# A change to a kernel

A Trainium2 kernel in Tile for eight cores. Each change is traced through the code before it is run; then its result is given, and at the end why.

## The inputs

From the reference program:

~~~python
D_MODEL = 1024
BATCH = 1
SEQ = 512
DEPTH = 1
HEAD_DIM = 64
ROPE_DIM = HEAD_DIM // 4
ROPE_THETA = 500000.0
DIFF_HEADS = 4
DIFF_V_DIM = 2 * HEAD_DIM
NSA_HEADS = 8
NSA_KV_HEADS = 2
NSA_GROUP = NSA_HEADS // NSA_KV_HEADS
N_BRANCH = 3
CMP_BLOCK = 32
CMP_STRIDE = 16
CMP_HIDDEN = 4 * HEAD_DIM
SEL_BLOCK = 64
SEL_TOP_N = 16
WINDOW = 512
D_FF = 2816
Q_BLOCK = 128
SEL_Q_CHUNK = 64
MIX_WIDTH = DIFF_HEADS * DIFF_V_DIM + NSA_HEADS * HEAD_DIM
IN_SIZES = (DIFF_HEADS * 2 * HEAD_DIM, DIFF_HEADS * 2 * HEAD_DIM, DIFF_HEADS * DIFF_V_DIM,
            NSA_HEADS * HEAD_DIM) + (NSA_KV_HEADS * HEAD_DIM,) * 6 + (NSA_HEADS * N_BRANCH,)
IN_WIDTH = sum(IN_SIZES)
EPS = 1e-6
NEG_INF = -1e30
FORCE_SCORE = 1e9
kernel_name = "hymba_diffattn_nsa_macaron_layer"
_drawn_inputs = setup_float32
def setup_float32(seed: int = 0) -> dict:
    key = jax.random.key(0)
    ks = jax.random.split(key, 26)
    f32 = jnp.float32
    L = DEPTH
    def w(k, shape, fan_in):
        return jax.random.normal(k, shape, f32) * fan_in ** -0.5
    def gain(k, n):
        return 1.0 + 0.1 * jax.random.normal(k, (L, n), f32)
    return {
        'x': jax.random.normal(ks[0], (BATCH, SEQ, D_MODEL), f32),
        'ff1_norm_pre': gain(ks[1], D_MODEL),
        'ff1_w_gate': w(ks[2], (L, D_MODEL, D_FF), D_MODEL),
        'ff1_w_up': w(ks[3], (L, D_MODEL, D_FF), D_MODEL),
        'ff1_w_down': w(ks[4], (L, D_FF, D_MODEL), D_FF),
        'ff1_norm_post': gain(ks[5], D_MODEL),
        'mix_norm_pre': gain(ks[6], D_MODEL),
        'w_in': w(ks[7], (L, D_MODEL, IN_WIDTH), D_MODEL),
        'lambda_q1': 0.1 * jax.random.normal(ks[8], (L, HEAD_DIM), f32),
        'lambda_k1': 0.1 * jax.random.normal(ks[9], (L, HEAD_DIM), f32),
        'lambda_q2': 0.1 * jax.random.normal(ks[10], (L, HEAD_DIM), f32),
        'lambda_k2': 0.1 * jax.random.normal(ks[11], (L, HEAD_DIM), f32),
        'diff_subln': gain(ks[12], DIFF_V_DIM),
        'cmp_pe_k': 0.1 * jax.random.normal(ks[13], (L, CMP_BLOCK, HEAD_DIM), f32),
        'cmp_k_w1': w(ks[14], (L, CMP_BLOCK * HEAD_DIM, CMP_HIDDEN), CMP_BLOCK * HEAD_DIM),
        'cmp_k_w2': w(ks[15], (L, CMP_HIDDEN, HEAD_DIM), CMP_HIDDEN),
        'cmp_pe_v': 0.1 * jax.random.normal(ks[16], (L, CMP_BLOCK, HEAD_DIM), f32),
        'cmp_v_w1': w(ks[17], (L, CMP_BLOCK * HEAD_DIM, CMP_HIDDEN), CMP_BLOCK * HEAD_DIM),
        'cmp_v_w2': w(ks[18], (L, CMP_HIDDEN, HEAD_DIM), CMP_HIDDEN),
        'w_out': w(ks[19], (L, MIX_WIDTH, D_MODEL), MIX_WIDTH),
        'mix_norm_post': gain(ks[20], D_MODEL),
        'ff2_norm_pre': gain(ks[21], D_MODEL),
        'ff2_w_gate': w(ks[22], (L, D_MODEL, D_FF), D_MODEL),
        'ff2_w_up': w(ks[23], (L, D_MODEL, D_FF), D_MODEL),
        'ff2_w_down': w(ks[24], (L, D_FF, D_MODEL), D_FF),
        'ff2_norm_post': gain(ks[25], D_MODEL),
    }
def setup_float32(seed=0):
    import zlib
    import numpy as np
    out = dict(_drawn_inputs(seed))
    spreads = {}
    factors = {'lambda_k1': 8.0, 'lambda_q2': 8.0, 'cmp_pe_k': 8.0}
    for name, (base, spread) in spreads.items():
        noise = np.random.default_rng([zlib.crc32(name.encode()), seed]).standard_normal(out[name].shape)
        drawn = base * np.exp(spread * noise) if base else spread * noise
        out[name] = jnp.asarray(drawn.astype(out[name].dtype))
    for name, factor in factors.items():
        out[name] = (out[name] * factor).astype(out[name].dtype)
    return out
def setup_inputs():
    return {k: jnp.asarray(v).astype(jnp.bfloat16) for k, v in setup_float32(0).items()}
~~~

## The kernel

This version passes the check below. Parts that the changes do not touch are left out, as marked.

~~~python
import math
import ml_dtypes
import numpy as np
import concourse.bass as bass
from concourse import mybir
BF = mybir.dt.bfloat16
F32 = mybir.dt.float32
ACT = mybir.ActivationFunctionType
ALU = mybir.AluOpType
AX = mybir.AxisListType
G = [list(range(8))]
NEG = -1e30
LAM_INIT = 0.8 - 0.6 * math.exp(-0.3 * 0)
SHARD4 = ("core_b", "hbm")
def input_shard_spec():
    return {
        "ff1_w_gate": (None, None, SHARD4),
        "ff1_w_up": (None, None, SHARD4),
        "ff1_w_down": (None, SHARD4, None),
        "ff2_w_gate": (None, None, SHARD4),
        "ff2_w_up": (None, None, SHARD4),
        "ff2_w_down": (None, SHARD4, None),
    }
def _consts():
    p = np.arange(128)
    tri_s = np.where(p[None, :] > p[:, None], NEG, 0.0)
    tri_t = np.where(p[:, None] > p[None, :], NEG, 0.0)
    perm = np.zeros((128, 128))
    for b in (0, 64):
        for i in range(8):
            perm[b + i + 8, b + i] = 1.0
            perm[b + i, b + i + 8] = 1.0
    pos = np.arange(512, dtype=np.float64)
    inv = 500000.0 ** (-np.arange(0, 16, 2, dtype=np.float64) / 16)
    ang = pos[None, :] * inv[:, None]
    c = np.ones((128, 512))
    s = np.zeros((128, 512))
    for b in (0, 64):
        c[b : b + 8] = np.cos(ang)
        c[b + 8 : b + 16] = np.cos(ang)
        s[b : b + 8] = -np.sin(ang)
        s[b + 8 : b + 16] = np.sin(ang)
    cm = np.zeros((128, 512))
    t = np.arange(512)
    for j in range(31):
        cm[j] = np.where(16 * j + 31 <= t, 0.0, NEG)
    cm[31] = np.where(t < 31, 0.0, NEG)
    cm[32:] = NEG
    big = np.concatenate([tri_s, tri_t, perm, c, s, cm], axis=1)
    return np.eye(128).astype(ml_dtypes.bfloat16), big.astype(ml_dtypes.bfloat16)
def kernel(tc, ins, outs):
    nc = tc.nc
    out = outs[0]
    sync, act, dve, pool, pe = nc.sync, nc.scalar, nc.vector, nc.gpsimd, nc.tensor
    ident_np, big_np = _consts()
    ident_d = nc.inline_tensor(ident_np, name="c_ident")
    big_d = nc.inline_tensor(big_np, name="c_big")
    with tc.sbuf_pool(name="sb", bufs=1) as sb, tc.psum_pool(name="ps", bufs=8) as pp:
        def T(shape, dt, name, tag=None, bufs=1):
            return sb.tile(shape, dt, name=name, tag=tag or name, bufs=bufs)
        p1cm = tc.sbuf_pool(name="p1", bufs=1)
        p1 = p1cm.__enter__()
        def T1(shape, dt, name):
            return p1.tile(shape, dt, name=name)
        def PS(name):
            return pp.tile([128, 512], F32, name=name, tag="ps")
        def after(ins_, dep, sync_=True):
            cls = mybir.DependencyClass.Sync if sync_ else mybir.DependencyClass.NoSync
            tc.add_manual_dep(
                ins_.ins, dep.ins.name, mybir.DependencyInfo(cls, mybir.DependencyReason.DATA), reason="order"
            )
        chain = []
        def load_late(dst, src, gate):
            d = sync.dma_start(out=dst, in_=src)
            after(d, gate)
            if len(chain) >= 3:
                after(d, chain[-3])
            chain.append(d)
        pid = sync.partition_id()
        half = pid // 4
        pidv = dve.partition_id()
        pidp = pe.partition_id()
        x = T1([128, 2, 1024], BF, "x")
        ident = T([128, 128], BF, "ident")
        xsrc = ins["x"][0]
        for t in range(2):
            sync.dma_start(out=x[:, t, :], in_=xsrc[bass.ds(half * 256 + t * 128, 128), :])
        act.dma_start(out=ident[:], in_=ident_d[:, :])
        gl0 = T([8, 128], BF, "gl0")
        act.dma_start(out=gl0[:], in_=ins["ff1_norm_pre"][0].rearrange("(k p) -> k p", p=128))
        CH = ((0, 256), (256, 384))
        def load_gu(pref, tile, last, dma, cb=None):
            for c0, n in CH:
                for j, nm in enumerate(("gate", "up")):
                    dma(
                        tile[:, :, j, c0 : c0 + n],
                        ins[f"{pref}_w_{nm}"][0].rearrange("(k p) f -> p k f", p=128)[:, :, c0 : c0 + n],
                    )
            for j, nm in enumerate(("gate", "up")):
                dma(
                    last[:, :, 64 * j : 64 * j + 64],
                    ins[f"{pref}_w_{nm}"][0].rearrange("(k p) f -> p k f", p=128)[:, :, 640:704],
                )
            if cb:
                cb()
        gu1 = T1([128, 8, 2, 640], BF, "gu1")
        gl1 = T1([128, 8, 128], BF, "gl1")
        gl = T([41, 128], BF, "gl")
        xo = T1([64, 1024], BF, "xo")
        def load_gl():
            for a in range(2):
                sync.dma_start(out=xo[32 * a : 32 * a + 32, :], in_=xsrc[bass.ds(pid * 32 + a * 256, 32), :])
        load_gu("ff1", gu1, gl1, lambda o_, i_: sync.dma_start(out=o_, in_=i_), load_gl)
        wd1 = T1([128, 6, 1024], BF, "wd1")
        w = ins["ff1_w_down"][0]
        sync.dma_start(out=wd1[:, 0:5, :], in_=w[0:640, :].rearrange("(i p) f -> p i f", p=128))
        sync.dma_start(out=wd1[64:128, 5, :], in_=w[640:704, :])
        big = T([128, 1920], BF, "big")
        tri_s, tri_t, perm = big[:, 0:128], big[:, 128:256], big[:, 256:384]
        ropec, ropes, cmask = big[:, 384:896], big[:, 896:1408], big[:, 1408:1920]
        wi = T([128, 8, 707], BF, "wi")
        hd = pid // 2
        wsrc = ins["w_in"][0].rearrange("(k p) f -> p k f", p=128)
        o = 0
        for off, n in (
            (1536 + pid * 64, 64),
            (pid * 64, 64),
            (512 + pid * 64, 64),
            (2048 + half * 64, 64),
            (2176 + half * 64, 64),
            (2304 + half * 64, 64),
            (2560 + half * 64, 64),
            (2432 + half * 64, 64),
            (2688 + half * 64, 64),
            (1024 + hd * 128, 128),
            (2816 + pid * 3, 3),
        ):
            sync.dma_start(out=wi[:, :, o : o + n], in_=wsrc[:, :, bass.ds(off, n)])
            o += n
        sync.dma_start(out=big[:], in_=big_d[:, :])
        w2 = T([128, 2, 2, 64], BF, "w2")
        per = T([32, 2, 64], BF, "per")
        for i, n in enumerate(("k", "v")):
            sync.dma_start(out=w2[:, i], in_=ins[f"cmp_{n}_w2"][0].rearrange("(h p) f -> p h f", p=128))
            sync.dma_start(out=per[:, i, :], in_=ins[f"cmp_pe_{n}"][0])
        lamv = T([128, 4, 64], BF, "lamv")
        for i, n in enumerate(("lambda_q1", "lambda_k1", "lambda_q2", "lambda_k2")):
            sync.dma_start(out=lamv[:, i, :], in_=ins[n][:, :].broadcast_to([128, 64]))
        w1 = T([128, 32, 256], BF, "w1")
        wo = T([128, 8, 1024], BF, "wo")
        def load_w1(i, h, gate):
            n = "kv"[i]
            load_late(
                w1[64 * i : 64 * i + 64, 16 * h : 16 * h + 16],
                ins[f"cmp_{n}_w1"][0][1024 * h : 1024 * h + 1024, :].rearrange("(q d) f -> d q f", d=64),
                gate,
            )
        dummy = T([128, 514], BF, "dummy")
        dve.memset(dummy[:], 0.0)
        def warm(n, gate, nm):
            p = PS(f"warm_{nm}")
            for i in range(n):
                d = dummy[:, bass.ds(pidp // 4, 512)] if nm == "a" and i == 0 else dummy[:, 0:512]
                mm = pe.matmul(p[:], lhsT=dummy[:, 0:128], rhs=d, start=(i == 0), stop=(i == n - 1))
                if i == 0 and gate is not None:
                    after(mm, gate)
        mhalf = T([128, 2], F32, "mhalf")
        pool.memset(mhalf[:], -0.5)
        eps = T([128, 1], F32, "eps")
        pool.memset(eps[:], 1e-6)
        gps = PS("gps")
        pe.matmul(gps[:, 0:8], lhsT=gl0[:], rhs=ident[0:8, 0:8], start=True, stop=True)
        warm(9, None, "s")
        gT0 = T([128, 8], F32, "gT0")
        dve.tensor_copy(gT0[:], gps[:, 0:8])
        ss = T([128, 2], F32, "ss")
        act.activation(eps[:], eps[:], ACT.Copy)
        junk = T1([128, 1024], BF, "junk")
        junk2 = T1([128, 1024], BF, "junk2")
        act.activation(junk[:], x[:, 0, :], ACT.Square, accum_out=ss[:, 0:1])
        ssb = T([128, 2], F32, "ssb")
        dve.scalar_tensor_tensor(
            junk2[:, 0:512], x[:, 1, 0:512], 1.0, x[:, 1, 0:512], op0=ALU.mult, op1=ALU.mult, accum_out=ssb[:, 0:1]
        )
        act.activation(junk2[:, 512:1024], x[:, 1, 512:1024], ACT.Square, accum_out=ssb[:, 1:2])
        dve.tensor_tensor(ss[:, 1:2], ssb[:, 0:1], ssb[:, 1:2], op=ALU.add)
        ms0 = T([128, 2], F32, "ms0")
        dve.tensor_scalar(ms0[:], ss[:], 1.0 / 1024, 1e-6, op0=ALU.mult, op1=ALU.add)
        r0 = T([128, 2], F32, "r0")
        r0op = pool.tensor_tensor(r0[:], ms0[:], mhalf[:], op=ALU.pow)
        ones = T([128, 128], BF, "ones")
        after(pool.memset(ones[:], 1.0), r0op, False)
        onesD = T([128, 128], BF, "onesD")
        after(pool.memset(onesD[:], 1.0 / 1024), r0op, False)
        onesV = T([128, 128], BF, "onesV")
        after(pool.memset(onesV[:], 1.0 / 128), r0op, False)
        dg0 = T1([128, 2, 128], BF, "dg0")
        for t in range(2):
            dve.tensor_scalar(dg0[:, t, :], ident[:], r0[:, t : t + 1], None, op0=ALU.mult)
        xT = T1([128, 8, 256], BF, "xT")
        for k2 in range(4):
            p = PS(f"xt{k2}")
            for kk in range(2):
                k = 2 * k2 + kk
                for t in range(2):
                    pe.matmul(
# ... lines 207 to 218 left out
        after(pool.dma_start(out=gl[40:41, :], in_=ins["diff_subln"][:, :]), r0op, False)
        def ffn(gu, gul, wd, rhs_of, pl, nm, mid, on_chunk, early=0):
            actT = pl.tile([128, 6, 256], BF, name=f"actT{nm}")
            sg = pl.tile([128, 6, 256], BF, name=f"sg{nm}")
# ... lines 223 to 263 left out
            def reduce_chunk(c):
                hp = PS(f"hps{nm}{c}")
                hv = hp[:, 0:128].rearrange("p (f a i) -> p f a i", f=2, a=2)
                gv = gots[c][:].rearrange("p (a j) f i -> p j a f i", a=2)
                for a in range(2):
                    for j in range(4):
                        mm = pe.matmul(hv[:, :, a, :], lhsT=ident[:], rhs=gv[:, j, a], start=(j == 0), stop=(j == 3))
                        if a == 0 and j == 0:
                            after(mm, dn_last[0], False)
                return on_chunk(c, hp, mm)
            for c in range(4):
                part = pl.tile([128, 8, 2, 32], BF, name=f"part{nm}{c}")
                got = pl.tile([128, 8, 2, 32], BF, name=f"got{nm}{c}")
                for kk in range(2):
# ... lines 278 to 296 left out
                    else:
                        dve.tensor_copy(dst, src)
                with tc.collective(replica_groups=G, shared_outs=[got[:]], sems=1, stream=f"rs{c}") as cc:
                    inc = cc.remote_dma_broadcast_einops(
                        got[:].rearrange("p r f i -> p r (f i)"),
                        part[:].rearrange("p r f i -> p r (f i)"),
                        remote_sem=cc.sems[0],
                        rearrange="R p s f -> s p R f",
                    )
                    cc.wait_inc(cc.sems[0], inc, acquire=[got[:]])
                gots.append(got)
            stats = [reduce_chunk(0), reduce_chunk(1)]
            stats[0]()
            stats.append(reduce_chunk(2))
            stats[1]()
            stats[2]()
            reduce_chunk(3)()
        class Norm:
            def __init__(self, nm, gain, g2, gx2, gnext, resid, xg):
                self.nm, self.gain, self.g2, self.gx2 = nm, gain, g2, gx2
                self.gnext, self.resid, self.xg = gnext, resid, xg
                self.q = T([128, 8, 2, 64], BF, f"q_{nm}", tag="nq")
                self.hg = T([128, 8, 64], BF, f"hg_{nm}", tag="hg")
                self.hgg = T([128, 8, 64], BF, f"hgg_{nm}", tag="hgg")
# ... lines 321 to 332 left out
                def stats():
                    for f in range(2 * c, 2 * c + 2):
                        pe.matmul(
                            self.st2[:, 0:64], lhsT=self.g2[:, f, :], rhs=q[:, f, 0], start=(f == 0), stop=(f == 7)
                        )
                        pe.matmul(
                            self.st[:, 0:128],
                            lhsT=onesD[:],
                            rhs=q[:, f].rearrange("p s i -> p (s i)"),
                            start=(f == 0),
                            stop=(f == 7),
                        )
                return stats
            def finish(self, sxx):
# ... lines 347 to 362 left out
                B = [T([128, 4, 64], F32, f"B_{nm}{h}", tag=f"nB{h}") for h in range(2)]
# ... lines 364 to 370 left out
                for h in range(2):
# ... lines 372 to 374 left out
                    after(yl, yp, False)
                    ev = T([128, 8, 256], BF, f"ev_{nm}{h}", tag=f"ev{h}")
                    with tc.collective(replica_groups=G, shared_outs=[ev[:]], sems=1, stream=f"ag{nm}{h}") as cc:
                        inc = cc.remote_dma_broadcast_einops(
                            ev[:],
                            yn[:].rearrange("p f i -> p (f i)"),
                            remote_sem=cc.sems[0],
                            repeat="R p f -> S p R f",
                        )
                        cc.wait_inc(cc.sems[0], inc, acquire=[ev[:]])
                    evs.append(ev[:].rearrange("p r (f a i) -> p f a r i", f=4, a=2))
                y = T([128, 8, 64], F32, f"y_{nm}")
                y_ = dve.tensor_tensor(y[:], self.hg[:], bc(r, 8), op=ALU.mult)
# ... lines 388 to 391 left out
        M = {}
# ... lines 393 to 410 left out
            def gain_bc(idx, fac, name):
                t = T([128, 8, 64], BF, name)
                op_ = dve.tensor_scalar(
                    t[:],
                    gTl[:, 8 * idx : 8 * idx + 8].unsqueeze(2).broadcast_to([128, 8, 64]),
                    fac,
                    None,
                    op0=ALU.mult,
                )
                if M.get("late"):
                    after(op_, M["late"], False)
                return t
            def gain_sq(idx, fac, name):
                col = T([128, 8], F32, f"{name}c")
                g = gTl[:, 8 * idx : 8 * idx + 8]
                op_ = dve.scalar_tensor_tensor(col[:], g, fac * fac / 1024, g, op0=ALU.mult, op1=ALU.mult)
                if M.get("late"):
                    after(op_, M["late"], False)
                t = T([128, 8, 128], BF, name)
                pool.tensor_copy(t[:], col[:].unsqueeze(2).broadcast_to([128, 8, 128]))
                return t
# ... lines 432 to 441 left out
        def sums1():
            xoT = M["xoT"]
            xsq = T1([128, 8, 64], BF, "xsq")
            act.activation(xsq[:], xoT[:], ACT.Square)
            sx = PS("sx")
            for k in range(8):
                pe.matmul(sx[:, 0:64], lhsT=onesD[:], rhs=xsq[:, k, :], start=(k == 0), stop=(k == 7))
            sxx = T([128, 64], F32, "sxx")
            dve.tensor_copy(sxx[:], sx[:, 0:64])
            M["sxx"] = sxx
# ... lines 452 to 454 left out
        def chunk1(c, hp, mm):
            if c == 0:
                for i, t_ in enumerate((ropec, ropes)):
                    M["rq"] = dve.tensor_copy(rq[:, i, :], t_[:, bass.ds(qt, 128)])
                sums1()
            M["rs_done"] = mm
            return M["na"].chunk(c, hp[:, 0:128])
# ... lines 462 to 472 left out
        def proj_part(p, c0, m, ks):
            for k in ks:
                mm = pe.matmul(
                    p[0:m, :].rearrange("p (a r i) -> p a r i", a=2, r=8),
                    lhsT=wi[:, k, c0 : c0 + m],
                    rhs=evs1[k // 4][:, k % 4],
                    start=(k == 0),
                    stop=(k == 7),
                )
                first.append(mm)
        def rope(p, rows, nm, dsts):
            a = T([128, 512], BF, f"ra_{nm}", tag="ra", bufs=2)
            act.copy(a[:], p[:])
            b = PS(f"rb_{nm}")
            pe.matmul(b[:], lhsT=perm, rhs=a[:], start=True, stop=True)
            u = T([128, 512], BF, f"ru_{nm}", tag="ru", bufs=2)
            dve.tensor_tensor(u[rows], a[rows], ropec[rows], op=ALU.mult)
            t = T([128, 512], BF, f"rt_{nm}", tag="rt", bufs=2)
            dve.tensor_tensor(t[rows], b[rows, :], ropes[rows], op=ALU.mult)
            for dst, r in dsts:
                dve.tensor_tensor(dst[r], u[r], t[r], op=ALU.add)
# ... lines 494 to 525 left out
        xq = p2.tile([128, 8, 128], BF, name="xq")
# ... lines 527 to 546 left out
        shp = p2.tile([128, 3, 128], BF, name="shp")
        ras = p2.tile([128, 128], BF, name="ras")
# ... lines 549 to 553 left out
        rus = p2.tile([128, 128], BF, name="rus")
        rts = p2.tile([128, 128], BF, name="rts")
# ... lines 556 to 565 left out
        evS = p2.tile([128, 8, 384], BF, name="evS")
        with tc.collective(replica_groups=G, shared_outs=[evS[:]], sems=1, stream="agS") as cc:
            inc = cc.remote_dma_broadcast_einops(
                evS[:], shp[:].rearrange("p f i -> p (f i)"), remote_sem=cc.sems[0], repeat="R p f -> S p R f"
            )
            cc.wait_inc(cc.sems[0], inc, acquire=[evS[:]])
        proj_part(pj1, 0, 128, range(4, 8))
        proj_part(pjk, 64, 128, range(8))
# ... lines 574 to 577 left out
        xg2 = p2.tile([128, 8, 64], F32, name="xg2")
        pool.tensor_tensor(xg2[:], x1[:], M["gf2"][:], op=ALU.mult)
        gx2b = p2.tile([128, 8, 64], F32, name="gx2b")
# ... lines 581 to 589 left out
        def s_phase(q, k, nm):
            negm = negms[nm] = T([128, 4], BF, f"nm_{nm}")
            for t in range(4):
                n = (t + 1) * 128
                p = PS(f"s_{nm}{t}")
                pe.matmul(p[:, 0:n], lhsT=q[:, t * 128 : n], rhs=k[:, 0:n], start=True, stop=False)
                pe.matmul(p[:, n - 128 : n], lhsT=ident[:], rhs=tri_s, start=False, stop=True)
                mx = dve.tensor_reduce(negm[:, t : t + 1], p[:, 0:n], axis=AX.X, op=ALU.max, negate=True)
                M["mx"] = mx
                if nm == "d":
                    after(mx, kvb, False)
        def max_row(q, row, nm):
            negm = negms[nm]
            p = PS(f"tr_{nm}")
            for t in range(4):
                pe.matmul(
                    p[:, t * 128 : t * 128 + 128],
                    lhsT=negm[:, t : t + 1].broadcast_to([128, 128]),
                    rhs=ident[:],
                    start=True,
                    stop=True,
                )
            act.copy(q[row : row + 1, :], p[row : row + 1, :])
        def st_phase(q, k, nm):
            pts = []
            for j in range(4):
# ... lines 616 to 624 left out
                act.activation(pt[:], p[:, 0:n], ACT.Exp, scale=0.125)
                pts.append(pt)
            return pts
        def pv_phase(pts, v_of, nv, nm):
            os_ = []
            per_bank = min(4, 512 // nv)
            for t in range(4):
                if t % per_bank == 0:
                    os_.append(PS(f"o_{nm}{t}"))
                c = (t % per_bank) * nv
                for j in range(t + 1):
# ... lines 636 to 644 left out
        def v_proj(t):
            p = PS(f"pv{t}")
            for k in range(8):
                pe.matmul(
                    p[:, 0:131],
                    lhsT=xn[:, k, t * 128 : t * 128 + 128],
                    rhs=wi[:, k, 576:707],
                    start=(k == 0),
                    stop=(k == 7),
                )
            act.copy(vall[:, t, 0:2, 0:64], p[:, 0:128].rearrange("p (s d) -> p s d", s=2))
            dve.tensor_scalar(gpre[:, t, :], p[:, 128:131], -44.0, None, op0=ALU.max)
# ... lines 657 to 667 left out
        gu2 = p2.tile([128, 8, 2, 640], BF, name="gu2")
        gl2 = p2.tile([128, 8, 128], BF, name="gl2")
        wd2 = p2.tile([128, 6, 1024], BF, name="wd2")
        parts = []
        load_gu("ff2", gu2, gl2, lambda o_, i_: parts.append((o_, i_)))
        for o_, i_ in parts[0:1]:
            load_late(o_, i_, kvb)
# ... lines 675 to 744 left out
        def a2a(src, st):
            dst = T([128, 8, 64], BF, f"r{st}")
            with tc.collective(replica_groups=G, shared_outs=[dst[:]], sems=1, stream=f"a2a{st}") as cc:
                inc = cc.remote_dma_broadcast_einops(
                    dst[:], src[:].rearrange("p s a i -> p s (a i)"), remote_sem=cc.sems[0], rearrange="R p s f -> s p R f"
                )
                cc.wait_inc(cc.sems[0], inc, acquire=[dst[:]])
            return dst
        sD = T([128, 8, 2, 32], BF, "sD")
        dve.tensor_copy(sD[:].rearrange("p s a i -> p a s i"), odp[:].rearrange("p (a s i) -> p a s i", a=2, s=8))
        rD = a2a(sD, "d")
        cp = PS("cp")
        for h in range(2):
            pe.matmul(cp[0:64, 0:31], lhsT=w2[:, 0, h, :], rhs=hg[:, h, :], start=(h == 0), stop=(h == 1))
        cp2 = PS("cp2")
        for h in range(2):
            pe.matmul(cp2[0:31, 0:64], lhsT=hg[:, 2 + h, :], rhs=w2[:, 1, h, :], start=(h == 0), stop=(h == 1))
        after(dve.tensor_copy(kcT[0:64, 0:31], cp[0:64, 0:31]), odv, False)
        dve.tensor_copy(vcx[0:31, 0:64], cp2[0:31, 0:64])
        gates = T([128, 4, 3], F32, "gates")
        act.activation(gates[:], gpre[:], ACT.Exp, scale=-1.0)
        act.activation(gates[:], gates[:], ACT.Ln, bias=1.0)
        act.activation(gates[:], gates[:], ACT.Exp, scale=-1.0)
        sc = PS("sc")
        for t in range(4):
            ts = slice(t * 128, t * 128 + 128)
            pe.matmul(sc[:, t * 32 : t * 32 + 32], lhsT=qn[:, ts], rhs=kcT[:, 0:32], start=True, stop=False)
            pe.matmul(sc[:, t * 32 : t * 32 + 32], lhsT=cmask[:, ts], rhs=ident[:, 0:32], start=False, stop=True)
        scv = sc[:, 0:128].rearrange("p (t c) -> p t c", t=4)
        negc = T([128, 4], F32, "negc")
        dve.tensor_reduce(negc[:], scv, axis=AX.X, op=ALU.max, negate=True)
        scs = T([128, 4, 32], F32, "scs")
        dve.tensor_tensor(scs[:], scv, negc[:].unsqueeze(2).broadcast_to([128, 4, 32]), op=ALU.add)
        act.activation(pc[:, :, 0:32], scs[:], ACT.Exp, scale=0.125)
        pts_w = st_phase(qw, kW, "w")
        stc = PS("stc")
        for t in range(4):
            pe.matmul(stc[:, t * 128 : t * 128 + 128], lhsT=pc[:, t, :], rhs=ident[:], start=True, stop=True)
        ptc = T([128, 512], BF, "ptc")
        act.copy(ptc[:], stc[:])
        osel = pv_phase(pts_s, lambda j: vall[:, j, 2, :], 65, "s")
        obs = []
        obl = [None]
        def branch(op_, b):
            ov = op_[:, 0:260].rearrange("p (t d) -> p t d", t=4)
            wt = T([128, 4], F32, f"wt{b}")
            rc = dve.reciprocal(wt[:], ov[:, :, 64])
            if b == 0:
                after(rc, sqDi, False)
            dve.tensor_tensor(wt[:], wt[:], gates[:, :, b], op=ALU.mult)
            ob = T([128, 4, 64], BF, f"ob{b}")
            if b == 1:
                for t in range(4):
                    act.activation(ob[:, t], ov[:, t, 0:64], ACT.Copy, scale=wt[:, t : t + 1])
            else:
                obl[0] = dve.tensor_tensor(ob[:], ov[:, :, 0:64], wt[:].unsqueeze(2).broadcast_to([128, 4, 64]), op=ALU.mult)
            obs.append(ob)
        branch(osel[0], 1)
        owin = pv_phase(pts_w, lambda j: vall[:, j, 3, :], 65, "w")
        lp = T([128, 2, 64], F32, "lp")
        lv = lamv[:].rearrange("p (b c) d -> p b c d", b=2)
        lop = dve.tensor_tensor(lp[:], lv[:, :, 0, :], lv[:, :, 1, :], op=ALU.mult)
        after(lop, M["late"], False)
        ls = T([128, 2], F32, "ls")
        dve.tensor_reduce(ls[:], lp[:], axis=AX.X, op=ALU.add)
        act.activation(ls[:], ls[:], ACT.Exp)
        nlam = T([128, 1], F32, "nlam")
        dve.tensor_tensor(nlam[:], ls[:, 1:2], ls[:, 0:1], op=ALU.subtract)
        dve.tensor_scalar(nlam[:], nlam[:], -LAM_INIT, None, op0=ALU.add)
        gsub = T([128, 1], F32, "gsub")
        lop = dve.tensor_scalar(gsub[:], gT[:, 40:41], 1.0 - LAM_INIT, None, op0=ALU.mult)
        after(lop, M["late"], False)
        rDv = rD[:].rearrange("p (h m) i -> p h m i", m=2)
        oD = T([128, 4, 64], F32, "oD")
        oDi = dve.scalar_tensor_tensor(oD[:], rDv[:, :, 1], nlam[:], rDv[:, :, 0], op0=ALU.mult, op1=ALU.add)
        load_late(*parts[1], oDi)
        load_late(*parts[2], oDi)
        sqD = T([128, 256], BF, "sqD")
        oDf = oD[:].rearrange("p h i -> p (h i)")
        sqDi = dve.tensor_tensor(sqD[:], oDf, oDf, op=ALU.mult)
        dps = PS("dps")
        dpsi = pe.matmul(dps[:, 0:256], lhsT=onesV[:], rhs=sqD[:], start=True, stop=True)
        oc = PS("oc")
        for t in range(4):
            pe.matmul(
                oc[:, t * 65 : t * 65 + 65], lhsT=ptc[:, t * 128 : t * 128 + 128], rhs=vcx[:], start=True, stop=True
            )
        branch(oc, 0)
        ob01 = T([128, 4, 64], BF, "ob01")
        dve.tensor_tensor(ob01[:], obs[0][:], obs[1][:], op=ALU.add)
        branch(owin[0], 2)
        M["obl"] = obl[0]
        rd = T([128, 256], F32, "rd")
        act.activation(rd[:], dps[:, 0:256], ACT.Ln, bias=eps[:])
        act.activation(rd[:], rd[:], ACT.Exp, scale=-0.5)
        oDn = T([128, 4, 64], BF, "oDn")
        oDni = dve.scalar_tensor_tensor(
            oDn[:].rearrange("p h i -> p (h i)"),
            oD[:].rearrange("p h i -> p (h i)"),
            gsub[:],
            rd[:],
            op0=ALU.mult,
            op1=ALU.mult,
        )
        after(oDni, M["obl"], False)
        onp = [PS("onp0"), PS("onp1")]
        for t in range(4):
            for b, ob in enumerate((ob01, obs[2])):
                for u in range(2):
                    pe.matmul(
                        onp[t // 2][64 * u : 64 * u + 64, (t % 2) * 128 : (t % 2) * 128 + 128],
                        lhsT=ob[:, t, :],
                        rhs=ident[:],
                        start=(b == 0),
                        stop=(b == 1),
                    )
        sN = T([128, 8, 2, 32], BF, "sN")
        act.copy(sN[:, :, 0], onp[0][:, 0:256].rearrange("p (s i) -> p s i", s=8))
        dve.tensor_copy(sN[:, :, 1], onp[1][:, 0:256].rearrange("p (s i) -> p s i", s=8))
        rN = a2a(sN, "n")
        hps2 = [PS(f"hps2_{c}") for c in range(4)]
        for ft in range(8):
            for hh in range(4):
                pe.matmul(
                    hps2[ft // 2][:, (ft % 2) * 64 : (ft % 2) * 64 + 64],
                    lhsT=wo[:, hh, ft * 128 : ft * 128 + 128],
                    rhs=oDn[:, hh, :],
                    start=(hh == 0 and ft % 2 == 0),
                    stop=False,
                )
        rNp = T([128, 4, 64], BF, "rNp")
        rNv = rN[:].rearrange("p (h b) i -> p h b i", b=2)
        for b in range(2):
            rNc = dve.tensor_copy(rNp[64 * b : 64 * b + 64], rNv[64 * b : 64 * b + 64, :, b])
        for o_, i_ in parts[3:]:
            load_late(o_, i_, rNc)
        stats = []
        nb = Norm("b", M["gp2"], g2b, gx2b, M["gf2"], x1, xg2)
        for ft in range(8):
            for hh in range(4):
                pe.matmul(
                    hps2[ft // 2][:, (ft % 2) * 64 : (ft % 2) * 64 + 64],
                    lhsT=wo[:, 4 + hh, ft * 128 : ft * 128 + 128],
                    rhs=rNp[:, hh, :],
                    start=False,
                    stop=(hh == 3 and ft % 2 == 1),
                )
            if ft % 2:
                stats.append(nb.chunk(ft // 2, hps2[ft // 2][:, 0:128]))
                if ft > 3:
                    stats[ft // 2 - 2]()
        stats[2]()
        stats[3]()
        x2, m2, evs2 = nb.finish(m1)
        x2h = T([128, 8, 64], BF, "x2h")
        x2l = T([128, 8, 64], BF, "x2l")
        dve.tensor_copy(x2h[:], x2[:])
        dve.tensor_tensor(x2l[:], x2[:], x2h[:], op=ALU.subtract)
        x2t = T([128, 512], F32, "x2t")
        def mid2():
            p = PS("x2p")
            for ft in range(8):
                hf = ft // 4
                for i, t in enumerate((x2h, x2l)):
                    pe.matmul(
                        p[64 * hf : 64 * hf + 64, (ft % 4) * 128 : (ft % 4) * 128 + 128],
                        lhsT=t[:, ft, :],
                        rhs=ident[:],
                        start=(i == 0),
                        stop=(i == 1),
                    )
            dve.tensor_copy(x2t[:], p[:])
        sq3 = T([128, 8, 64], BF, "sq3")
        hg3 = T([128, 8, 64], BF, "hg3")
        def chunk3(c, hp, mm):
            if c == 0:
                M["fin"] = PS("fin")
                M["fst"] = PS("fst")
            fin, fst = M["fin"], M["fst"]
            cs = slice(2 * c, 2 * c + 2)
            h = hp[:, 0:128].rearrange("p (f i) -> p f i", f=2)
            dve.tensor_tensor(hg3[:, cs], h, M["gp3"][:, cs], op=ALU.mult)
            act.activation(sq3[:, cs], h, ACT.Square)
            def stats():
                for ft in range(2 * c, 2 * c + 2):
                    hf = ft // 4
                    pe.matmul(
                        fin[64 * hf : 64 * hf + 64, (ft % 4) * 128 : (ft % 4) * 128 + 128],
                        lhsT=hg3[:, ft, :],
                        rhs=ident[:],
                        start=True,
                        stop=True,
                    )
                for ft in range(2 * c, 2 * c + 2):
                    for u in range(2):
                        pe.matmul(
                            fst[64 * u : 64 * u + 64, 0:1],
                            lhsT=sq3[:, ft, :],
                            rhs=onesD[:, 0:1],
                            start=(ft == 0),
                            stop=(ft == 7),
                        )
            return stats
        ffn(gu2, gl2, wd2, lambda k: evs2[k // 4][:, k % 4, bass.ds(pidp // 4, 1)].squeeze(1), p2, "B", mid2, chunk3, early=3)
        lnf = T([128, 1], F32, "lnf")
        act.activation(lnf[:], M["fst"][:, 0:1], ACT.Ln, bias=eps[:])
        rf = T([128, 1], F32, "rf")
        act.activation(rf[:], lnf[:], ACT.Exp, scale=-0.5)
        ov = out[0].rearrange("(a r i) f -> a i r f", a=2, r=8)
        for q in range(2):
            qs = slice(256 * q, 256 * q + 256)
            fo = T([128, 256], BF, f"fo{q}")
            dve.scalar_tensor_tensor(fo[:], M["fin"][:, qs], rf[:], x2t[:, qs], op0=ALU.mult, op1=ALU.add)
            allf = T([128, 8, 256], BF, f"allf{q}", tag=f"ev{q}")
            with tc.collective(replica_groups=G, shared_outs=[allf[:]], sems=1, stream=f"fin{q}") as cc:
                inc = cc.remote_dma_broadcast_einops(allf[:], fo[:], remote_sem=cc.sems[0], repeat="R p f -> S p R f")
                cc.wait_inc(cc.sems[0], inc, acquire=[allf[:]])
            for hf in range(2):
                for a in range(2):
                    sync.dma_start(
                        out=ov[a][:, :, hf * 512 + 256 * q : hf * 512 + 256 * q + 256],
                        in_=allf[64 * hf + 32 * a : 64 * hf + 32 * a + 32],
                    )
        p2cm.__exit__(None, None, None)
~~~

## The check

Each version is built for the chip and then run in the instruction-level simulator with its race detector on. The run must end, and the outputs must be finite and agree with the reference within bounds. A version can fail by a data race, a semaphore race, a deadlock, NaN or inf, wrong values, a read of memory that it has not written, or a refusal by the build. The simulator fills memory that was never written with NaN and refuses most reads of bytes that still belong to an earlier tile. Tile gives a tile its slot at its first write; tiles of one tag take their slots in the order in which the code first writes them, while other ready work may be reordered; a deadlock over slots is found when the kernel is built. The race detector takes semaphore waits and drains, with what follows from them, as order. Queue order serves between TensorE's matmuls and transposes, except in the row-tile case below; on another engine it does not order a compute instruction's write after an earlier compute instruction's read, whatever the distance. It also counts as data races, when nothing orders them, two engines on one PSUM bank and 32-partition quadrant, reads included; two matmuls from different row tiles of one tiling mode into one bank and quadrant; and two Pool instructions in which different Q7 cores both read or both write the same 16 partitions, the cores being counted from each operand's start partition. A wait on an engine's compute instruction covers its earlier compute instructions. Most reads of SBUF or PSUM bytes last written under another tensor's name are refused, padding included.

## Change 1, to the kernel above

~~~diff
--- before.py
+++ after.py
@@ -3,6 +3,7 @@
 import numpy as np
 import concourse.bass as bass
 from concourse import mybir
+from concourse.libnrt import PhysicalAddress, get_dma_mask_from_physical, logical_to_physical_core_id
 BF = mybir.dt.bfloat16
 F32 = mybir.dt.float32
 ACT = mybir.ActivationFunctionType
@@ -951,18 +952,44 @@
         rf = T([128, 1], F32, "rf")
         act.activation(rf[:], lnf[:], ACT.Exp, scale=-0.5)
         ov = out[0].rearrange("(a r i) f -> a i r f", a=2, r=8)
+        fos, allfs = [], []
         for q in range(2):
             qs = slice(256 * q, 256 * q + 256)
             fo = T([128, 256], BF, f"fo{q}")
             dve.scalar_tensor_tensor(fo[:], M["fin"][:, qs], rf[:], x2t[:, qs], op0=ALU.mult, op1=ALU.add)
-            allf = T([128, 8, 256], BF, f"allf{q}", tag=f"ev{q}")
-            with tc.collective(replica_groups=G, shared_outs=[allf[:]], sems=1, stream=f"fin{q}") as cc:
-                inc = cc.remote_dma_broadcast_einops(allf[:], fo[:], remote_sem=cc.sems[0], repeat="R p f -> S p R f")
-                cc.wait_inc(cc.sems[0], inc, acquire=[allf[:]])
+            fos.append(fo)
+            allfs.append(T([128, 8, 256], BF, f"allf{q}", tag=f"ev{q}"))
+        with tc.collective(replica_groups=G, shared_outs=[t[:] for t in allfs], sems=2, stream="fin") as cc:
+            for arm in tc.SwitchCoreId([mybir.EngineType.Pool], n=256):
+                me = arm.logical % 8
+                root = logical_to_physical_core_id(arm.logical - me, arm.node_id_4)
+                pa = PhysicalAddress.from_phys(root, node_id=arm.pa.node_id)
+                mask = get_dma_mask_from_physical(arm.pa.phys, root)
+                for q in range(2):
+                    cc.remote_dma(
+                        allfs[q][:, me, :],
+                        fos[q][:],
+                        remote_sem=cc.sems[q],
+                        pid=pa.pnc,
+                        routing_id=pa.rid,
+                        dma_engine_mask=mask,
+                    )
+                if me == 0:
+                    inc = sum(
+                        bin(
+                            get_dma_mask_from_physical(
+                                logical_to_physical_core_id(arm.logical + r, arm.node_id_4), root
+                            )
+                        ).count("1")
+                        for r in range(8)
+                    )
+                    for q in range(2):
+                        cc.wait_inc(cc.sems[q], inc, acquire=[allfs[q][:]])
+        for q in range(2):
             for hf in range(2):
                 for a in range(2):
                     sync.dma_start(
                         out=ov[a][:, :, hf * 512 + 256 * q : hf * 512 + 256 * q + 256],
-                        in_=allf[64 * hf + 32 * a : 64 * hf + 32 * a + 32],
+                        in_=allfs[q][64 * hf + 32 * a : 64 * hf + 32 * a + 32],
                     )
         p2cm.__exit__(None, None, None)
~~~

### Trace

1. The diff, hunk by hunk.
- Import hunk: adds `PhysicalAddress`, `get_dma_mask_from_physical` and `logical_to_physical_core_id`. It touches no memory.
- `fos, allfs = [], []`: both `fo{q}` tiles ([128, 256] BF) and both `allf{q}` tiles ([128, 8, 256] BF, tags `ev0` and `ev1`) are made before any sending.
- Collectives: two (`fin0`, `fin1`, one semaphore each) become one (`fin`, `sems=2`, both `allfs` in `shared_outs`).
- Body: `remote_dma_broadcast_einops` becomes per-core arms on Pool with two `cc.remote_dma` calls. `cc.wait_inc` moves under `if me == 0`.
- Output loop: the four `sync.dma_start` per `q` now come after the collective and read `allfs[q]`. They stand outside the arms.

2. Space and slots. `fo0` and `fo1` already had a tag each, and `allf0` and `allf1` keep tags `ev0` and `ev1`. No tile is added or grows. One `allf` is 8 * 256 * 2 = 4096 bytes per partition, the same as an `ev` tile of [128, 8, 256]. Each of the two tags has one slot, and each gets one new tile here. Neither new tile needs the other's slot, so making both before sending creates no cycle between them.

3. The producers. `fo0` reads `M["fin"][:, 0:256]` and `x2t[:, 0:256]`, `fo1` reads columns 256 to 511, and both use `rf`. These VectorE operations have one PSUM tensor input and one SBUF tensor input, as before. Does moving them together alter PSUM use? The only new ordering is that both precede the sends, and no PSUM operand is added. This closes.

4. Addresses of the sends, by hand. For logical core 0, `me` = 0 and the root is logical 0. The core sends `fos[0]` to `allfs[0][:, 0, :]` and `fos[1]` to `allfs[1][:, 0, :]`. Core 3 has `me` = 3, and `arm.logical - me` = 0, so it targets `allfs[q][:, 3, :]` on the root. Core 7 fills index 7. Source and destination are both [128, 256] BF. Together the root receives indices 0 to 7, each once and disjoint, which is the layout the old `repeat="R p f -> S p R f"` gave: partition, source rank, column. The root's data is complete.

5. Semaphores on the root. Could one wait be met by the other stream's increments? `remote_sem=cc.sems[q]` and `cc.wait_inc(cc.sems[q], inc, ...)` use a separate semaphore for each `q`. The expected `inc` sums the set bits of the mask from each of the eight cores to the root. On core 0, `arm.logical + r` runs over 0 to 7, which are the senders, and each sender computes its own mask with the same function from `arm.pa.phys` and `root`. If each selected engine posts one increment, the sum matches. The Trainium skill's page on DMA says a completion counts the participating engines, and that only the full count means all data landed. A wait for the full sum over eight senders fits that. How `remote_dma` counts its engines is not printed; nothing printed contradicts the sum.

6. Old readers of the root's slots. Tags `ev0` and `ev1` last held `ev_b0` and `ev_b1`, written by the collectives in `nb.finish(m1)` and read through `evs2` in the second `ffn`. Can a peer write `allf` while the root still reads `ev_b`? `shared_outs=[t[:] for t in allfs]` declares both destinations to the collective, as the old form did for one. `fo` also depends on `M["fin"]`, which follows the second feed-forward's cross-core exchange of partial sums: a peer cannot obtain the root's final chunk until the root has sent it. The root's last up/gate matmuls on `evs2` feed those partials. So that overwrite closes by data dependence, apart from the omitted lines of `ffn`.

7. Now a middle core, say 3. Which lines write `allfs[q]` on core 3? `cc.remote_dma(allfs[q][:, me, :], ...)` is executed by core 3 but addresses core 0, through `pid=pa.pnc` and `routing_id=pa.rid`, both derived from `root`. Core 0's own copy goes to core 0. Cores 1, 2 and 4 to 7 also address core 0. No core addresses core 3. The removed broadcast had `S` on the destination side, so it delivered each `fo` to every core; that delivery has no replacement.

8. Does core 3 read `allfs[q]`? The output loop is
`sync.dma_start(out=ov[a][:, :, ...], in_=allfs[q][64 * hf + 32 * a : 64 * hf + 32 * a + 32])`.
It stands after the `with` block, under neither `arm` nor `me == 0`, so all eight cores issue it. For `q` = 0, `hf` = 0, `a` = 0 it reads partitions 0 to 31, all eight rank slices. For the last trip, `q` = 1, `hf` = 1, `a` = 1, it reads partitions 96 to 127. On core 3 none of these bytes was written as `allf0` or `allf1`. Even slice 3, its own result, was sent away and not kept.

9. What do those bytes hold on core 3? The slots of `ev0` and `ev1` were last filled under the names `ev_b0` and `ev_b1` by the gather inside `nb.finish(m1)`. Could the declaration in `shared_outs` count as a write? It states where remote data may land, and the printed code puts no data there on core 3. The `acquire=[allfs[q][:]]` is also inside `if me == 0`, so core 3 does not even execute the acquisition. The checker refuses most reads of SBUF bytes last written under another tensor's name, so the first output DMA on a non-root core likely meets a refusal. Were the read let through, `out` on that core would get normalised activations in place of the result.

10. Could the other cores be stopped earlier? They have no wait for the final data, so nothing blocks them: core 3 issues its two sends and goes on to its output DMAs, possibly well before core 0's wait is met. On the root, all eight senders do send, so its two waits can be met. A hang does not follow from the printed lines.

11. The build. `SwitchCoreId([mybir.EngineType.Pool], n=256)` yields one arm per logical id, and for ids 8 and above `arm.logical - me` is the base of that group of eight. A wait that appears in some arms only is unusual, but no printed line shows a builder check that refuses it. Operands are SBUF tiles, legal for DMA; none is in PSUM.

12. Weighing. The root's gather stands: slices, shapes and separate semaphores agree. The fault certain on every schedule is on cores 1 to 7: the unconditional output DMAs read `allfs[q]`, while every `remote_dma` is directed at the root. A run that consulted only core 0's result and tolerated those reads would succeed, but the refusal applies to reads, not only to compared outputs. Wrong values on the other cores rank second, and a build objection to the one-sided wait third. The forecast is a refused read of another tile's bytes.

Verdict before the run: it reads memory that it has not written, or goes out of bounds (chance of passing: 17 in 100).

### Result

The version read memory that it had not written, or went out of bounds.

~~~text
concourse.bass_interp.WorkerFailure: Worker process crashed during simulation: 2 (exit code 1), 3 (exit code 1), 4 (exit code 1), 5 (exit code 1), 6 (exit code 1), 7 (exit code 1), 8 (exit code 1)
Worker 2 raised RuntimeError: Attempt to read data for sbuf tensor allf0_1713 (id: 186) accessed memory that's potentially conflicting with
- ev_b0_1394 (line 61, id: 164)
(The other workers' errors are in this exception's `raised`, and on stderr.)
~~~

## Trying a fix

Steps 8 and 9 found this: the unguarded output DMAs read `allf0` in workers 2 to 8, likely cores 1 to 7, over bytes of `ev_b0`. The `q` = 1 reads of `allf1` share the slip. Only the root may issue either set.

~~~diff
--- before.py
+++ after.py
@@ -986,10 +986,12 @@
                     for q in range(2):
                         cc.wait_inc(cc.sems[q], inc, acquire=[allfs[q][:]])
-        for q in range(2):
-            for hf in range(2):
-                for a in range(2):
-                    sync.dma_start(
-                        out=ov[a][:, :, hf * 512 + 256 * q : hf * 512 + 256 * q + 256],
-                        in_=allfs[q][64 * hf + 32 * a : 64 * hf + 32 * a + 32],
-                    )
+        for arm in tc.SwitchCoreId([mybir.EngineType.Pool], n=256):
+            if arm.logical % 8 == 0:
+                for q in range(2):
+                    for hf in range(2):
+                        for a in range(2):
+                            pool.dma_start(
+                                out=ov[a][:, :, hf * 512 + 256 * q : hf * 512 + 256 * q + 256],
+                                in_=allfs[q][64 * hf + 32 * a : 64 * hf + 32 * a + 32],
+                            )
         p2cm.__exit__(None, None, None)
~~~

The output DMAs run only in root arms, after the join, so they wait for the full announced counts and read all eight received slices. Pool issues them because the printed switch covers Pool. No tile is added. The main risk is that `out` stays unwritten on the other seven cores: if the check compares every core's output, the gather to one root is itself the next fault. A second switch with empty arms is a smaller risk. Chance of passing: 48 in 100.

The patched version passed the check.

The pass bears out that the unguarded reads of `allfs` were the fault, and that the simulator's check accepts the seven other cores not storing to `out`; it does not show that a user of those cores' outputs would (not run on a chip). The patch cures the stale read and keeps the gather to one root. It gives up issue of these stores from `sync`. Putting the stores inside the existing `if me == 0` is another place to try.

## Why change 1 failed

The deciding rule, that most reads of SBUF or PSUM bytes last written under another tensor's name are refused, comes from the check's text. Before the change, the push with `repeat="R p f -> S p R f"` filled `allf` on every core, so the same unguarded output loop read only received data.

On a chip (not run) the seven cores would store old `ev_b` bytes, or bytes of uncertain age, to their `out`. If each core has its own `out`, seven are wrong; if it is shared, they may overwrite the root's result. The printed lines do not say which.

The trace in hindsight. The forecast before the first run was right and by the true cause. Steps 7 to 9 decided it, apart from the remark on the acquisition in step 9.

Step 9 says that core 3 "does not even execute the acquisition": `cc.wait_inc` by default executes nothing on any core, and the joined count also covers core 3's reads after the join. Step 10's "They have no wait for the final data" is also wrong: an access after the join to a buffer named in `acquire=`, here `allfs[q]`, waits for the largest count over the arms. The join pads the other arms up to that count, so the rest of the step, that no final data holds those cores back and that no hang follows, survives.

Step 5's engine count remained unprinted; the patched version's pass with the same `inc` supports it in the simulator. Step 6 leaned partly on omitted lines of `ffn`.

To carry over. When a broadcast to all cores is replaced by sends to one root, list every later reader of the destination on each core and check that only cores which receive the data read it; a wait count joined across arms does not put bytes there.
